# A change to a kernel

A Trainium2 kernel in Tile for eight cores. Each change is traced through the code before it is run; then its result is given, and at the end why.

## The inputs

From the reference program:

~~~python
D_MODEL = 1024
BATCH = 1
SEQ = 512
DEPTH = 2
CTX_LEN = 256
GRID_W = 64
N_HEADS = 16
N_KV_HEADS = 4
HEAD_DIM = 64
GROUP = N_HEADS // N_KV_HEADS
WINDOW = 128
BLOCK = 128
ROPE_BASE = 10000.0
ROPE_AXIS_DIM = HEAD_DIM // 2
GLA_HEADS = 4
GLA_DK = (D_MODEL // 2) // GLA_HEADS
GLA_DV = D_MODEL // GLA_HEADS
GLA_RANK = 16
GLA_NORMALIZER = 16.0
GLA_CHUNK = 64
D_FF = 4 * D_MODEL
N_MOD = 6
EPS = 1e-6
ATT_Q = N_HEADS * HEAD_DIM
ATT_KV = N_KV_HEADS * HEAD_DIM
GLA_K = GLA_HEADS * GLA_DK
GLA_V = GLA_HEADS * GLA_DV
IN_SIZES = (ATT_Q, ATT_KV, ATT_KV, GLA_K, GLA_K, GLA_V, GLA_V, 2 * GLA_RANK, D_MODEL, D_MODEL)
D_IN = ATT_Q + 2 * ATT_KV + 2 * GLA_K + 2 * GLA_V + 2 * GLA_RANK + 2 * D_MODEL
kernel_name = "hybrid_gqa_gla_prefix_dit"
NEG = -1e30
_drawn_inputs = setup_float32
def setup_float32(seed: int = 0) -> dict:
    key = jax.random.key(0)
    ks = jax.random.split(key, 20)
    nrm = lambda k, shape, s: jax.random.normal(k, shape, dtype=jnp.float32) * s
    D = D_MODEL
    return {
        "x": nrm(ks[0], (BATCH, SEQ, D), 1.0),
        "c": nrm(ks[1], (BATCH, D), 1.0),
        "ctx": nrm(ks[2], (BATCH, CTX_LEN, D), 1.0),
        "c_ctx": nrm(ks[3], (D,), 1.0),
        "w_mod": nrm(ks[4], (DEPTH, D, N_MOD * D), 0.5 * D ** -0.5),
        "b_mod": nrm(ks[5], (DEPTH, N_MOD * D), 0.02),
        "g_norm1": 1.0 + nrm(ks[6], (DEPTH, D), 0.1),
        "w_in": nrm(ks[7], (DEPTH, D, D_IN), D ** -0.5),
        "q_gain": 1.0 + nrm(ks[8], (DEPTH, HEAD_DIM), 0.1),
        "k_gain": 1.0 + nrm(ks[9], (DEPTH, HEAD_DIM), 0.1),
        "sink": nrm(ks[10], (DEPTH, N_HEADS), 0.5),
        "w_decay": nrm(ks[11], (DEPTH, 2, GLA_RANK, GLA_K), GLA_RANK ** -0.5),
        "b_decay": nrm(ks[12], (DEPTH, 2, GLA_K), 0.5),
        "gla_gain": 1.0 + nrm(ks[13], (DEPTH, GLA_DV), 0.1),
        "w_branch_attn": nrm(ks[14], (DEPTH, ATT_Q, D), ATT_Q ** -0.5),
        "w_branch_gla": nrm(ks[15], (DEPTH, GLA_V, D), GLA_V ** -0.5),
        "w_out": nrm(ks[16], (DEPTH, D, D), D ** -0.5),
        "g_norm2": 1.0 + nrm(ks[17], (DEPTH, D), 0.1),
        "w_ff1": nrm(ks[18], (DEPTH, D, D_FF), D ** -0.5),
        "w_ff2": nrm(ks[19], (DEPTH, D_FF, D), D_FF ** -0.5),
    }
def setup_float32(seed=0):
    import zlib
    import numpy as np
    out = dict(_drawn_inputs(seed))
    spreads = {}
    factors = {'q_gain': 8.0, 'k_gain': 8.0, 'sink': 8.0, 'gla_gain': 3.615}
    for name, (base, spread) in spreads.items():
        noise = np.random.default_rng([zlib.crc32(name.encode()), seed]).standard_normal(out[name].shape)
        drawn = base * np.exp(spread * noise) if base else spread * noise
        out[name] = jnp.asarray(drawn.astype(out[name].dtype))
    for name, factor in factors.items():
        out[name] = (out[name] * factor).astype(out[name].dtype)
    return out
def setup_inputs():
    return {k: jnp.asarray(v).astype(jnp.bfloat16) for k, v in setup_float32(0).items()}
~~~

## The kernel

This version passes the check below. Parts that the changes do not touch are left out, as marked.

~~~python
import ml_dtypes
import numpy as np
import concourse.bass as bass
from concourse import mybir
from concourse.kernels.custom_comms.mesh import tile_mesh_allgather_device, tile_mesh_alltoall_device
BF = mybir.dt.bfloat16
F16 = mybir.dt.float16
F32 = mybir.dt.float32
AF = mybir.ActivationFunctionType
ALU = mybir.AluOpType
AX = mybir.AxisListType
GROUPS = [list(range(8))]
EPS = 1e-6
ALL8 = ("core_a", "core_b", "hbm")
def input_shard_spec():
    return {
        "x": (None, None, ALL8),
        "ctx": (None, None, ALL8),
        "g_norm1": (None, ALL8),
        "g_norm2": (None, ALL8),
        "gla_gain": (None, "hbm"),
        "sink": (None, ALL8),
# ... lines 23 to 30 left out
def make_consts():
    i = np.arange(128)
    same = (i[:, None] // 64) == (i[None, :] // 64)
    ident = np.eye(128, dtype=np.float32)
    tri_f = ((i[:, None] <= i[None, :]) & same).astype(np.float32)
    tri_b = ((i[:, None] >= i[None, :]) & same).astype(np.float32)
    neg = np.float32(-1e30)
    q, k = i[:, None], i[None, :]
    ms = np.concatenate([np.where(k >= q, 0, neg), np.where(k <= q, 0, neg)], 1)
    mt = np.concatenate([np.where(q >= k, 0, neg), np.where(q <= k, 0, neg)], 1)
    tok = np.arange(512)
    inv = (np.float32(10000.0) ** (-np.arange(16, dtype=np.float32) * np.float32(2.0) / np.float32(32))).astype(np.float32)
    cos = np.zeros((512, 64), np.float32)
    sin = np.zeros((512, 64), np.float32)
    for a, pos in enumerate((tok // 64, tok % 64)):
        ang = pos.astype(np.float32)[:, None] * inv[None, :]
        c, s = np.cos(ang), np.sin(ang)
        cos[:, a * 32:a * 32 + 32] = np.concatenate([c, c], 1)
        sin[:, a * 32:a * 32 + 32] = np.concatenate([-s, s], 1)
    cos = cos.reshape(4, 128, 64).transpose(1, 0, 2).reshape(128, 256)
    sin = sin.reshape(4, 128, 64).transpose(1, 0, 2).reshape(128, 256)
    c16 = np.concatenate([ident, tri_f, tri_b, cos, sin], 1).astype(np.float16)
    cb = np.concatenate([ident, tri_f, tri_b, ms, mt], 1).astype(ml_dtypes.bfloat16)
    return np.ascontiguousarray(c16), np.ascontiguousarray(cb)
class Stream:
    def __init__(self, name, T, v):
        self.name, self.T, self.v = name, T, v
        self.nt, self.nch = T // 128, T // 64
        self.subs = [self]
    def sub(self, t):
        n = self.nt // len(self.subs)
        return self.subs[t // n], t % n
def kernel(tc, ins, outs):
    from contextlib import ExitStack
    with ExitStack() as es:
        build(tc, ins, outs, es)
def build(tc, ins, outs, es):
    nc = tc.nc
    PE, V, S, SP = nc.tensor, nc.vector, nc.scalar, nc.sync
    cst = es.enter_context(tc.sbuf_pool(name="cst", bufs=1))
    wp = es.enter_context(tc.sbuf_pool(name="wp", bufs=1))
    ap_ = es.enter_context(tc.sbuf_pool(name="act", bufs=1))
    tp_ = es.enter_context(tc.sbuf_pool(name="tmp", bufs=1))
    psm = es.enter_context(tc.psum_pool(name="psm", bufs=2))
    pss = es.enter_context(tc.psum_pool(name="pss", bufs=3))
    ppo = es.enter_context(tc.psum_pool(name="ppo", bufs=1))
    pst = es.enter_context(tc.psum_pool(name="pst", bufs=2))
    pid_sp = nc.sync.partition_id()
    pid_v = nc.vector.partition_id()
    pid_s = nc.scalar.partition_id()
    def scoped(fn):
        def run(*a, **k):
            tag = "".join(x.name for x in a if isinstance(x, Stream))
            lay = "".join(str(x) for x in a[:1] if isinstance(x, int))
            with nc.named_scope(fn.__name__ + lay + tag):
                return fn(*a, **k)
        return run
    def T_(pool, shape, dt, name, bufs=None, tag=None):
        kw = {}
        if bufs:
            kw["bufs"] = bufs
        return pool.tile(shape, dt, name=name, tag=tag or name, **kw)
    def mm_tile(shape=None, dt=F32):
        return psm.tile(shape or [128, 512], dt, name="mm", tag="mm")
    def sc_tile(shape=None, dt=F32):
        return pss.tile(shape or [128, 512], dt, name="sc", tag="sc")
    def tp_tile(shape=None, dt=F32):
        return pst.tile(shape or [128, 512], dt, name="tp", tag="tp")
    X = Stream("x", 512, 0)
    C = Stream("c", 256, 1)
    X.subs = [Stream("x0", 256, 0), Stream("x1", 256, 0)]
    SUBS = [C] + X.subs
    SH = Stream("s", 256, 0)
    t16, tbf = make_consts()
    cbf = T_(cst, [128, 896], BF, "cbf")
    c16 = T_(cst, [128, 896], F16, "c16")
    rows = T_(cst, [26, 128], BF, "rows")
    rowsb = T_(cst, [8, 128], BF, "rowsb")
    ones = T_(cst, [128, 2], BF, "ones")
    nc.vector.memset(ones[:], 1.0)
    warm = T_(cst, [128, 2], F32, "warm")
    S.activation(out=warm[:], in_=ones[:], func=AF.Tanh)
    GP = nc.gpsimd
    S.dma_start(out=rows[0:8, :], in_=ins["c"][0].rearrange("(k p) -> k p", p=128))
    S.dma_start(out=rows[8:16, :], in_=ins["c_ctx"].rearrange("(k p) -> k p", p=128))
    S.dma_start(out=rows[16:22, :], in_=ins["b_mod"][0].rearrange("(j e p) -> j e p", e=8, p=128)[:, bass.ds(pid_s, 1), :])
    GP.dma_start(out=rows[22:24, :], in_=ins["g_norm1"][:, :])
    GP.dma_start(out=rows[24:26, :], in_=ins["g_norm2"][:, :])
    SP.dma_start(out=cbf[:, 0:384], in_=nc.inline_tensor(tbf, name="ctb")[:, 0:384])
    xs = {}
    for s, key in ((C, "ctx"), (X, "x")):
        xs[s] = T_(tp_, [128, s.nt, 128], BF, "xs" + s.name, tag="kt0" + s.name)
        SP.dma_start(out=xs[s][:], in_=ins[key][0].rearrange("(t p) c -> p t c", p=128))
    loads = []
    lim = [3]
    SYNC = mybir.DependencyInfo(mybir.DependencyClass.Sync, mybir.DependencyReason.DATA)
    NOSYNC = mybir.DependencyInfo(mybir.DependencyClass.NoSync, mybir.DependencyReason.DATA)
    def wload(out, in_, after=None):
        i = SP.dma_start(out=out, in_=in_)
        if after is not None:
            tc.add_manual_dep(i.ins, after.ins.name, SYNC, reason="load after")
        if len(loads) >= lim[0]:
            tc.add_manual_dep(i.ins, loads[-lim[0]].ins.name, SYNC, reason="bounded weight loads")
        loads.append(i)
    wmod, wtok, wfe, wa, wb, wo, w1, w2 = ({} for _ in range(8))
    def load_mod(l, js):
        src = ins["w_mod"][l].rearrange("(k p) c -> p k c", p=128)
        for j in js:
            wmod[l, j] = T_(wp, [128, 8, 128], BF, "wmod", bufs=6)
            for k in ((0, 8),) if l == 0 else ((0, 4), (4, 8)):
                wload(wmod[l, j][:, k[0]:k[1], :], src[:, k[0]:k[1], bass.ds(pid_sp * 128 + j * 1024, 128)])
    def load_tok(l):
        src = ins["w_in"][l].rearrange("(k p) c -> p k c", p=128)
        wtok[l] = T_(wp, [128, 8, 416], BF, "wtok")
        kv = pid_sp // 2
        for o, n, off in ((0, 128, pid_sp * 128), (128, 64, kv * 64 + 1024), (192, 32, 4608), (224, 64, kv * 64 + 1280),
                          (288, 128, pid_sp * 128 + 2560)):
            wload(out=wtok[l][:, :, o:o + n], in_=src[:, :, bass.ds(off, n)])
    def load_feat(l, after=None):
        src = ins["w_in"][l].rearrange("(k p) c -> p k c", p=128)
        wfe[l] = T_(wp, [128, 5, 8, 128], BF, "wfe")
        kv = pid_sp // 2
        offs = (kv * 128 + 1536, kv * 128 + 2048, pid_sp * 128 + 3584, pid_sp * 128 + 4640, pid_sp * 128 + 5664)
        for j in (1, 0, 2, 3, 4):
            for k in ((0, 8),) if l == 0 else ((0, 4), (4, 8)):
                wload(out=wfe[l][:, j, k[0]:k[1]], in_=src[:, k[0]:k[1], bass.ds(offs[j], 128)], after=after)
    def load_rest(l):
        for d, nm, key in ((wa, "wa", "w_branch_attn"), (wb, "wb", "w_branch_gla"), (wo, "wo", "w_out")):
            d[l] = T_(wp, [128, 8, 128], BF, nm)
            src = ins[key][l].rearrange("(k p) c -> p k c", p=128)
            for k in (0, 4):
                wload(out=d[l][:, k:k + 4], in_=src[:, k:k + 4])
        w1[l] = T_(wp, [128, 8, 512], BF, "w1")
        src = ins["w_ff1"][l].rearrange("(k p) c -> p k c", p=128)
        for k in range(0, 8, 2):
            wload(out=w1[l][:, k:k + 2], in_=src[:, k:k + 2])
        w2[l] = T_(wp, [128, 4, 1024], BF, "w2")
        src = ins["w_ff2"][l].rearrange("(k p) c -> p k c", p=128)
        for k in range(4):
            wload(out=w2[l][:, k:k + 1], in_=src[:, k:k + 1])
    load_mod(0, (1, 0))
    load_tok(0)
    id16 = c16[:, 0:128]
    idb = cbf[:, 0:128]
    trib = [cbf[:, 128:256], cbf[:, 256:384]]
    tri16 = [c16[:, 128:256], c16[:, 256:384]]
    mS = [cbf[:, 384:512], cbf[:, 512:640]]
    mT = [cbf[:, 640:768], cbf[:, 768:896]]
    idf = T_(cst, [128, 128], F32, "idf")
    V.tensor_copy(out=idf[:], in_=idb)
    gain, wd, sink8, cosg, sing, gain16 = ({} for _ in range(6))
    def after(i, anchor):
        tc.add_manual_dep(i.ins, anchor.ins.name, NOSYNC, reason="order")
        return i
    def late_rows():
        S.dma_start(out=rowsb[0:6, :], in_=ins["b_mod"][1].rearrange("(j e p) -> j e p", e=8, p=128)[:, bass.ds(pid_s, 1), :])
        S.dma_start(out=rowsb[6:8, :], in_=ins["gla_gain"][:, :])
        pv = tp_tile([128, 8], BF)
        PE.transpose(pv[:], rowsb[:], idb[0:8, 0:8])
        V.tensor_copy(out=cols[:, 26:34], in_=pv[:])
        V.tensor_scalar(out=gainh[:], in0=cols[:, 32:34], scalar1=0.5, scalar2=None, op0=ALU.mult)
    def layer_consts(l, anchor):
        class Q:
            def __init__(self, e):
                self.e = e
            def __getattr__(self, k):
                return lambda *a, **kw: after(getattr(self.e, k)(*a, **kw), anchor)
        CQ, V = Q(S if l == 0 else GP), Q(nc.vector)
        gain[l] = T_(cst, [128, 192], BF, f"gain{l}")
        CQ.dma_start(out=gain[l][:, 0:128].rearrange("p (h d) -> p h d", h=2), in_=ins["q_gain"][l:l + 1, :].unsqueeze(1).to_broadcast([128, 2, 64]))
        CQ.dma_start(out=gain[l][:, 128:192], in_=ins["k_gain"][l:l + 1, :].to_broadcast([128, 64]))
        wd[l] = T_(cst, [128, 256], BF, f"wd{l}")
        V.memset(wd[l][:], 0.0)
        CQ.dma_start(out=wd[l][64:80, 0:128], in_=ins["w_decay"][l, 0])
        CQ.dma_start(out=wd[l][80:96, 128:256], in_=ins["w_decay"][l, 1])
        CQ.dma_start(out=wd[l][96:97, :].rearrange("p (d c) -> p d c", d=2), in_=ins["b_decay"][l:l + 1])
        sk = T_(cst, [128, 2], BF, f"sk{l}")
        CQ.dma_start(out=sk[:], in_=ins["sink"][l:l + 1, :].to_broadcast([128, 2]))
        sink8[l] = T_(cst, [128, 2], F32, f"sink8_{l}")
        V.tensor_scalar(out=sink8[l][:], in0=sk[:], scalar1=8.0, scalar2=None, op0=ALU.mult)
        gain16[l] = T_(cst, [128, 192], F16, f"g16_{l}")
        V.tensor_copy(out=gain16[l][:], in_=gain[l][:])
        cosg[l] = T_(cst, [128, 4, 192], F16, f"cosg{l}")
        sing[l] = T_(cst, [128, 4, 192], F16, f"sing{l}")
        for h in (0, 2):
            g = gain[l][:, h * 64:h * 64 + 64]
# ... lines 217 to 227 left out
    def rsqrt(t, scale):
        I32 = mybir.dt.int32
        n = 1
        for dim in t.shape[1:]:
            n *= dim
        tv = t[:] if len(t.shape) == 2 else t[:].rearrange("p a b -> p (a b)")
        y = T_(tp_, [128, 16], F32, "rsy", bufs=2)
        u = T_(tp_, [128, 16], F32, "rsu", bufs=2)
        yv, uv = y[:, 0:n], u[:, 0:n]
        V.tensor_scalar(out=tv, in0=tv, scalar1=scale, scalar2=EPS, op0=ALU.mult, op1=ALU.add)
        V.tensor_scalar(out=yv.bitcast(I32), in0=tv.bitcast(I32), scalar1=1, scalar2=None, op0=ALU.arith_shift_right)
        V.tensor_scalar(out=yv.bitcast(I32), in0=yv.bitcast(I32), scalar1=-1.0, scalar2=float(0x5f3759df), op0=ALU.mult, op1=ALU.add)
        for it in range(2):
            V.tensor_tensor(out=uv, in0=yv, in1=yv, op=ALU.mult)
            V.scalar_tensor_tensor(out=uv, in0=uv, scalar=-0.5, in1=tv, op0=ALU.mult, op1=ALU.mult)
            V.scalar_tensor_tensor(out=tv if it == 1 else yv, in0=uv, scalar=1.5, in1=yv, op0=ALU.add, op1=ALU.mult)
    pv = tp_tile([128, 26], BF)
    PE.transpose(pv[:], rows[:], idb[0:26, 0:26])
# ... lines 246 to 249 left out
    th = T_(cst, [128, 16], F32, "th")
    S.activation(out=th[:], in_=hc[:], func=AF.Tanh)
    sc = T_(cst, [128, 16], BF, "scv")
    V.scalar_tensor_tensor(out=sc[:], in0=th[:], scalar=1.0, in1=hc[:], op0=ALU.add, op1=ALU.mult)
    gainh = T_(cst, [128, 2], F32, "gainh")
    mods = {0: {}, 1: {}}
    def compute_mod(l, js):
        with nc.named_scope(f"mod{l}"):
            for j in js:
                pm = tp_tile([128, 2])
                for k in range(8):
                    PE.matmul(pm[:], wmod[l, j][:, k, :], sc[:].rearrange("p (v k) -> p k v", v=2)[:, k, :], start=(k == 0), stop=(k == 7))
                o = T_(cst, [128, 2], F32, f"mod{l}{j}")
                bias = cols[:, 16 + 10 * l + j:17 + 10 * l + j]
                if j in (1, 4):
                    n = j // 3
                    V.tensor_scalar(out=o[:], in0=pm[:], scalar1=bias, scalar2=1.0, op0=ALU.add, op1=ALU.add)
                    V.tensor_scalar(out=o[:], in0=o[:], scalar1=cols[:, 22 + 2 * n + l:23 + 2 * n + l], scalar2=None, op0=ALU.mult)
                elif j == 2:
# ... lines 269 to 272 left out
    def M(l, s, j):
        return mods[l][j][:, s.v:s.v + 1]
    xT = {}
    for s in SUBS:
# ... lines 277 to 281 left out
        V.tensor_copy(out=xT[s][:], in_=p[:])
    def exchange(out, in_, stream, **pat):
        wait_ns = 1500 if out.shape[-1] * out.shape[1] < 512 else 3000
        with tc.collective(replica_groups=GROUPS, shared_outs=[out], sems=1, stream=stream) as cc:
            inc = cc.remote_dma_broadcast_einops(out, in_, remote_sem=cc.sems[0], **pat)
            cc.wait_inc(cc.sems[0], inc, acquire=[out], expected_ns=wait_ns)
    def allgather(out, in_, s):
        exchange(out, in_, s.name, repeat="R p f -> S p R f")
    def alltoall(out, in_, s):
        exchange(out, in_, s.name, rearrange="R p S f -> S p R f")
    def rows_bcast(rstd, s):
        pb = tp_tile([128, s.T])
        for t in range(s.nt):
            PE.matmul(pb[:, t * 128:(t + 1) * 128], rstd[:, t:t + 1].to_broadcast([128, 128]), idf[:], start=True, stop=True)
        return pb
    def tok_stats(s, sq, name):
        pq = tp_tile([128, s.nt])
        for t in range(s.nt):
            PE.matmul(pq[:, t:t + 1], sq[:, t * 128:(t + 1) * 128], ones[:, 0:1], start=True, stop=True)
        ssm = T_(tp_, [128, s.nt], F32, "ssm" + s.name, bufs=2)
        V.tensor_copy(out=ssm[:], in_=pq[:])
        sse = T_(tp_, [128, 8, s.nt], F32, "sse" + s.name, bufs=2)
        allgather(sse[:], ssm[:], s)
        return sse
    def norm_sq(s, x):
        sq = T_(tp_, [128, s.T], BF, "sq" + s.name)
        S.activation(out=sq[:], in_=x[:], func=AF.Square)
        return sq
    def norm_xa(s, x, A):
        xa = T_(tp_, [128, s.T], F32, "xa" + s.name)
        return xa, V.tensor_scalar(out=xa[:], in0=x[:], scalar1=A, scalar2=None, op0=ALU.mult)
    @scoped
    def norm_stats(s, x, A):
        sq = norm_sq(s, x)
        sse = tok_stats(s, sq, "n")
        return norm_xa(s, x, A)[0], sse
    def norm_apply(s, xa, rs, B):
        pb = rows_bcast(rs, s)
        V.tensor_tensor(out=xa[:], in0=xa[:], in1=pb[:], op=ALU.mult)
        hm = T_(tp_, [128, s.T], BF, "hm" + s.name)
        i = V.tensor_scalar(out=hm[:], in0=xa[:], scalar1=B, scalar2=None, op0=ALU.add)
        hh = T_(ap_, [128, 8, s.T], BF, "h" + s.name)
        allgather(hh[:], hm[:], s)
        return hh, i
    @scoped
    def norm_h(s, st, B):
        xa, sse = st
        tot = T_(tp_, [128, s.nt], F32, "tot" + s.name, bufs=2)
        V.tensor_reduce(out=tot[:], in_=sse[:].rearrange("p r t -> p t r"), axis=AX.X, op=ALU.add)
        rsqrt(tot, 1.0 / 1024)
        return norm_apply(s, xa, tot, B)[0]
# ... lines 333 to 341 left out
    def proj_feat(l, s, h, j):
        p = mm_tile([128, s.T])
        for i, u in enumerate(s.subs):
            for k in range(8):
                PE.matmul(p[:, i * u.T:(i + 1) * u.T], wfe[l][:, j, k, :], h[u][:, k, :], start=(k == 0), stop=(k == 7))
        return p
    @scoped
    def qkv(l, s, h, full, u, t0):
        q0 = 0 if full else 128
        nh = 3 if full else 1
        raw = T_(tp_, [128, 2, 224], F32, "raw" + u.name)
        sq = T_(tp_, [128, 2, 192], BF, "qsq" + u.name, tag="qsq" + str(int(u is X.subs[0])))
        for t in range(2):
            p = mm_tile([128, 416])
# ... lines 356 to 361 left out
        ss = T_(tp_, [128, 2, nh], F32, "qss" + u.name)
        V.tensor_reduce(out=ss[:], in_=sq[:, :, q0:192].rearrange("p t (h d) -> p t h d", d=64), axis=AX.X, op=ALU.add)
        rsqrt(ss, 1.0 / 64)
        zn = T_(tp_, [128, 2, 192], F16, "zn" + u.name, tag="zn" + str(int(u is X.subs[0])))
        V.tensor_tensor(out=zn[:, :, q0:192].rearrange("p t (h d) -> p t h d", d=64), in0=rv,
                        in1=ss[:].unsqueeze(3).to_broadcast([128, 2, nh, 64]), op=ALU.mult)
        qr = T_(tp_, [128, 2, 224], F16, "qr" + u.name)
        S.activation(out=qr[:, :, 192:224], in_=raw[:, :, 192:224], func=AF.Copy)
        if s is X:
            t1 = T_(tp_, [128, 2, 192], F16, "rt1")
            V.tensor_tensor(out=t1[:], in0=zn[:], in1=cosg[l][:, t0:t0 + 2], op=ALU.mult)
            t2 = T_(tp_, [128, 2, 192], F16, "rt2")
            v4 = lambda a: a.rearrange("p t (g f i) -> p (t g) f i", f=2, i=16)
            for f in range(2):
                V.tensor_tensor(out=v4(t2[:])[:, :, f, :], in0=v4(zn[:])[:, :, 1 - f, :], in1=v4(sing[l][:, t0:t0 + 2])[:, :, f, :], op=ALU.mult)
            V.tensor_tensor(out=qr[:, :, 0:192], in0=t1[:], in1=t2[:], op=ALU.add)
        else:
            V.tensor_tensor(out=qr[:, :, q0:192], in0=zn[:, :, q0:192],
                            in1=gain16[l][:, q0:192].unsqueeze(1).to_broadcast([128, 2, 192 - q0]), op=ALU.mult)
        pk = tp_tile([96, 256], F16)
        for t in range(2):
            PE.transpose(pk[:, t * 128:(t + 1) * 128], qr[:, t, 128:224], id16)
        V.tensor_copy(out=KT[s][0:96, t0 * 128:t0 * 128 + 256], in_=pk[:])
        if full:
            pq = tp_tile([128, 256], F16)
            for t in range(2):
                PE.transpose(pq[:, t * 128:(t + 1) * 128], qr[:, t, 0:128], id16)
# ... lines 389 to 391 left out
    def attention(l, s, QT):
        mxs, kls = {}, {}
        for u in s.subs:
            mx = T_(tp_, [128, 3, 2, 2], F32, "mx", bufs=3)
            mxs[u] = mx
            for bb in range(2):
                b = s.subs.index(u) * 2 + bb
                kts = []
                if s is X:
                    lo, hi = max(b - 1, 0), min(b + 2, 4)
                    kts = [(X, t) for t in range(lo, hi)]
                    n = (hi - lo) * 128
                    for hh in range(2):
                        p = sc_tile()
                        PE.matmul(p[:, 0:n], QT[:, b, hh, :], KT[X][:, lo * 128:hi * 128], start=True, stop=False)
                        if b > 0:
                            PE.matmul(p[:, 0:128], idb, mS[0], start=False, stop=(b == 3))
                        if b < 3:
                            PE.matmul(p[:, n - 128:n], idb, mS[1], start=False, stop=True)
                        V.reduce_max(out=mx[:, 1, bb, hh:hh + 1], in_=p[:, 0:n], axis=AX.X)
                kls[b] = kts + [(C, 0), (C, 1)]
                p = sc_tile([128, 2, 256])
                for hh in range(2):
                    PE.matmul(p[:, hh, :], QT[:, b, hh, :], KT[C][:, :], start=True, stop=True)
                V.reduce_max(out=mx[:, 0, bb, :], in_=p[:], axis=AX.X)
        return mxs, kls
    @scoped
    def att_out(l, s, QT, mk, us):
        mxs, kls = mk
        res = {}
        for u in us:
            mx = mxs[u]
            nm = T_(tp_, [128, 2, 2], BF, "nm", bufs=2)
            skb = sink8[l][:].unsqueeze(1).to_broadcast([128, 2, 2])
            V.tensor_tensor(out=mx[:, 0], in0=mx[:, 0], in1=skb, op=ALU.max)
            if s is X:
                V.tensor_tensor(out=mx[:, 0], in0=mx[:, 0], in1=mx[:, 1], op=ALU.max)
            V.tensor_scalar(out=nm[:], in0=mx[:, 0], scalar1=-1.0, scalar2=None, op0=ALU.mult)
            V.tensor_tensor(out=mx[:, 2], in0=nm[:], in1=skb, op=ALU.add)
            esk = T_(tp_, [128, 2, 2], F32, "esk", bufs=2)
            S.activation(out=esk[:], in_=mx[:, 2], func=AF.Exp, scale=0.125)
            po = ppo.tile([128, 4, 128], F32, name="po", tag="po")
            for bb in range(2):
                b = s.subs.index(u) * 2 + bb
                kts = kls[b]
                PT = T_(tp_, [128, 6, 256], BF, "PT", bufs=2)
                for i in range(0, len(kts), 2):
                    grp = kts[i:i + 2]
                    p = sc_tile([128, 2, 256])
                    for g, (ks, t) in enumerate(grp):
                        PE.matmul(p[:, g, :], KT[ks][:, t * 128:(t + 1) * 128], QT[:, b].rearrange("p h q -> p (h q)"), start=True, stop=False)
                        m = None
                        if ks is X and t == b - 1:
                            m = mT[0]
                        if ks is X and t == b + 1:
                            m = mT[1]
                        if m is not None:
                            PE.matmul(p[:, g, :].rearrange("p (h q) -> p h q", h=2), idb, m.unsqueeze(1).to_broadcast([128, 2, 128]), start=False, stop=False)
                        for hh in range(2):
                            PE.matmul(p[:, g, hh * 128:(hh + 1) * 128], nm[:, bb, hh:hh + 1].to_broadcast([128, 128]), idb, start=False, stop=(hh == 1))
                    S.activation(out=PT[:, i:i + len(grp), :], in_=p[:, 0:len(grp), :], func=AF.Exp, scale=0.125)
                for hh in range(2):
                    for i, (ks, t) in enumerate(kts):
                        PE.matmul(po[:, 2 * bb + hh, 0:65], PT[:, i, hh * 128:(hh + 1) * 128], VG[ks][:, t, 63:128], start=(i == 0), stop=(i == len(kts) - 1))
            rc = T_(tp_, [128, 4], F32, "rc", bufs=2)
            V.tensor_tensor(out=rc[:].unsqueeze(2), in0=po[:, :, 0:1], in1=esk[:].rearrange("p b h -> p (b h)").unsqueeze(2), op=ALU.add)
            V.reciprocal(rc[:], rc[:])
            on = T_(tp_, [128, 4, 64], BF, "on", bufs=2)
            V.tensor_tensor(out=on[:], in0=po[:, :, 1:65], in1=rc[:].unsqueeze(2).to_broadcast([128, 4, 64]), op=ALU.mult)
            pt = tp_tile([128, 256], BF)
            for bb in range(2):
                PE.transpose(pt[:, bb * 128:(bb + 1) * 128], on[:, 2 * bb:2 * bb + 2, :].rearrange("p h d -> p (h d)"), idb)
            At = T_(tp_, [128, u.T], BF, "At" + u.name)
            V.tensor_copy(out=At[:], in_=pt[:])
            res[u] = T_(ap_, [128, 8, u.T], BF, "A" + u.name)
            allgather(res[u][:], At[:], u)
        return res
    lnst = {}
    def tanh(out, in_):
        i = S.activation(out=out, in_=in_, func=AF.Tanh, scale=0.5)
        tc.add_manual_dep(i.ins, lnst["last"].ins.name, NOSYNC, reason="table order")
    @scoped
    def gla_z(l, s, g16, t0):
        pz = sc_tile([128, 2, 256])
        for t in range(2):
            PE.matmul(pz[:, t, :], KT[s][:, (t0 + t) * 128:(t0 + t + 1) * 128], wd[l][:], start=True, stop=True)
        lnst["last"] = S.activation(out=g16[:, t0:t0 + 2, :], in_=pz[:], func=AF.Softplus, scale=-1.0)
    @scoped
    def gla_prep(l, s, h, full, g16):
        pk = proj_feat(l, s, h, 1)
        gk = T_(tp_, [128, s.T], BF, "gk" + s.name)
        S.activation(out=gk[:], in_=pk[:], func=AF.Copy)
        if full:
            pq = proj_feat(l, s, h, 0)
            gq = T_(tp_, [128, s.T], BF, "gq" + s.name)
            S.activation(out=gq[:], in_=pq[:], func=AF.Copy, scale=float(128 ** -0.5))
        r = dict(qin=[None, None], kin=[None, None], ktok=[None, None], dl=[None, None])
        for d in range(2):
            pb = sc_tile([128, s.T])
            for t in range(s.nt):
                PE.matmul(pb[:, t * 128:(t + 1) * 128], g16[:, t, d * 128:(d + 1) * 128], tri16[d], start=True, stop=True)
            dl = T_(tp_, [128, s.nch], F32, f"dl{d}" + s.name)
            S.activation(out=dl[:].unsqueeze(2), in_=pb[:].rearrange("p (c k) -> p c k", k=64)[:, :, (63 if d == 0 else 0):(64 if d == 0 else 1)], func=AF.Exp, scale=-1.0 / 16)
            em = T_(tp_, [128, s.T], BF, "em" + s.name)
            S.activation(out=em[:], in_=pb[:], func=AF.Exp, scale=1.0 / 16)
            if full:
                ep = T_(tp_, [128, s.T], BF, "ep" + s.name)
                S.activation(out=ep[:], in_=pb[:], func=AF.Exp, scale=-1.0 / 16)
                qin = T_(tp_, [128, s.T], BF, f"qin{d}" + s.name)
                V.tensor_tensor(out=qin[:], in0=gq[:], in1=ep[:], op=ALU.mult)
# ... lines 502 to 510 left out
        return r
    class GState:
        pass
    @scoped
    def gla_states(l, s, r, gs):
        for d in range(2):
            order = list(range(s.nch)) if d == 0 else list(range(s.nch - 1, -1, -1))
            pks = [(sc_tile if d == 0 else mm_tile)([128, s.nt, 128]) for _ in range(2)]
            for hf in range(2):
                for t in range(s.nt):
                    PE.matmul(pks[hf][:, t, :], r["ktok"][d][hf * 64:hf * 64 + 64, t * 128:(t + 1) * 128],
                              VG[s][hf * 64:hf * 64 + 64, t, 128:256], start=True, stop=True)
            for n, c in enumerate(order):
                kv = pks[c % 2][:, c // 2, :]
                U = T_(tp_, [128, 128], F32, f"U{d}", bufs=4)
                if gs.U[d] is None:
                    V.tensor_copy(out=U[:], in_=kv)
                else:
                    V.scalar_tensor_tensor(out=U[:], in0=gs.U[d][:], scalar=gs.dl[d], in1=kv, op0=ALU.mult, op1=ALU.add)
                gs.Sb[(s, d, c)] = gs.cur[d]
                dlc = r["dl"][d][:, c:c + 1]
                if not (s is X and n == s.nch - 1):
                    Sb = T_(tp_, [128, 128], BF, f"Sb{d}_{s.name}{c}")
                    S.activation(out=Sb[:], in_=U[:], func=AF.Copy, scale=dlc)
                    gs.cur[d] = Sb
                gs.U[d], gs.dl[d] = U, dlc
    @scoped
    def gla_out(l, s, h, r, gs):
        aT = [None, None]
        for d in range(2):
            pa = sc_tile([128, s.nt, 128])
            for t in range(s.nt):
                sl = slice(t * 128, (t + 1) * 128)
                PE.matmul(pa[:, t, :], r["kin"][d][:, sl], r["qin"][d][:, sl], start=True, stop=True)
            aT[d] = T_(tp_, [128, s.nt, 128], BF, f"aT{d}" + s.name)
            V.tensor_tensor(out=aT[d][:], in0=pa[:], in1=trib[d].unsqueeze(1).to_broadcast([128, s.nt, 128]), op=ALU.mult)
# ... lines 547 to 549 left out
        sil = T_(tp_, [128, s.T], BF, "sil" + s.name)
        V.scalar_tensor_tensor(out=sil[:], in0=tg[:], scalar=1.0, in1=pg[:], op0=ALU.add, op1=ALU.mult)
        po = tp_tile([128, s.T])
        for t in range(s.nt):
            sl = slice(t * 128, (t + 1) * 128)
            ops = []
            for d in range(2):
                ops.append((po[:, sl], VG[s][:, t, 128:256], aT[d][:, t, :]))
            for d in range(2):
                for hf in range(2):
# ... lines 560 to 572 left out
    def gla_send(l, s, st):
# ... lines 574 to 580 left out
        for i, u in enumerate(s.subs):
            G = T_(tp_, [128, u.T], BF, "G" + u.name, tag="hm" + u.name)
# ... lines 583 to 588 left out
    def gates(l, s, h):
        ts = []
        for j in (3, 4):
            p = proj_feat(l, s, h, j)
            t = T_(tp_, [128, s.T], BF, f"gt{j}" + s.name)
            tanh(t[:], p[:])
            ts.append(t)
        return ts
    @scoped
    def branch(l, s, A, G, gt):
# ... lines 599 to 607 left out
        Y = T_(ap_, [128, 8, s.T], BF, "Y" + s.name)
# ... lines 609 to 630 left out
    def ff_bias(l):
        with nc.named_scope(f"ffb{l}"):
            sh = T_(cst, [128, 2], BF, "shs")
            V.tensor_copy(out=sh[:], in_=mods[l][3][:])
            sa = T_(cst, [128, 8, 2], BF, "sha")
            allgather(sa[:], sh[:], SH)
            return sa
    def ff_bias2(l, sa):
        with nc.named_scope(f"ffb{l}"):
            p = tp_tile([128, 4, 2])
            for f in range(4):
                for k in range(8):
                    PE.matmul(p[:, f, :], w1[l][:, k, f * 128:(f + 1) * 128], sa[:, k, :], start=(k == 0), stop=(k == 7))
            shift2[l] = T_(cst, [128, 4, 2], F32, f"shift2_{l}")
            V.tensor_copy(out=shift2[l][:], in_=p[:])
# ... lines 646 to 678 left out
    def ff_sum(l, s, rcv):
        nonlocal mark
        p = mm_tile([128, s.T])
        for r in range(8):
            PE.matmul(p[:], idb, rcv[:, r, :], start=(r == 0), stop=(r == 7))
        x2 = T_(ap_, [128, s.T], F32, "xT" + s.name, bufs=2)
        mark = V.scalar_tensor_tensor(out=x2[:], in0=p[:], scalar=M(l, s, 5), in1=xT[s][:], op0=ALU.mult, op1=ALU.add)
        xT[s] = x2
# ... lines 687 to 701 left out
    st, h = {}, {}
    ALLS = Stream("a", 768, 0)
# ... lines 704 to 715 left out
    load_feat(0, after=last)
    SP.dma_start(out=c16[:], in_=nc.inline_tensor(t16, name="ct16")[:, :])
    SP.dma_start(out=cbf[:, 384:896], in_=nc.inline_tensor(tbf, name="ctb2")[:, 384:896])
# ... lines 719 to 721 left out
    def post_steps(l, s, A, G, gt):
        Y = branch(l, s, A, G, gt)
# ... lines 724 to 732 left out
        st = norm_stats(s, xT[s], M(1, s, 1))
        yield
        h[s] = norm_h(s, st, M(1, s, 0))
    def split(g):
        return {u: [t[:, i * 256:(i + 1) * 256] for t in g] for i, u in enumerate(X.subs)}
    def newstate():
        gs = GState()
        gs.U, gs.dl, gs.cur, gs.Sb = [None, None], [None, None], [None, None], {}
        return gs
    g16, gp, A, G, gt, st = {}, {}, {}, {}, {}, {}
    QT = QTt
    x0, x1 = X.subs
    def inproj(l, s, u, full):
        t0 = 2 * s.subs.index(u)
        qkv(l, s, h, full, u, t0)
        if t0 == 0:
            g16[s] = T_(tp_, [128, s.nt, 256], F16, "g16" + s.name)
        gla_z(l, s, g16[s], t0)
    gs = newstate()
    inproj(0, C, C, True)
    inproj(0, X, x0, True)
    inproj(0, X, x1, True)
    gp[C] = gla_prep(0, C, h, True, g16[C])
    mkC = attention(0, C, QT[C])
    gla_states(0, C, gp[C], gs)
    A.update(att_out(0, C, QT[C], mkC, [C]))
    gp[X] = gla_prep(0, X, h, True, g16[X])
    late_rows()
    compute_mod(0, (2, 3, 4, 5))
# ... lines 762 to 774 left out
    G.update(gla_send(0, X, stX))
    gt.update(split(gates(0, X, h)))
    lim[0] = 2
    load_mod(1, range(6))
    load_tok(1)
    load_feat(1)
    next(pc)
    p0 = post_steps(0, x0, A[x0], G[x0], gt[x0])
    p1 = post_steps(0, x1, A[x1], G[x1], gt[x1])
    next(p0)
    compute_mod(1, range(6))
    next(p1)
    next(pc)
    next(p0)
    next(pc, None)
    layer_consts(1, mark)
    next(p1)
    gs = newstate()
    sa = ff_bias(1)
    next(p0)
    next(p1)
    load_rest(1)
    next(p0)
    inproj(1, C, C, False)
    next(p1)
    next(p0, None)
    gp[C] = gla_prep(1, C, h, False, g16[C])
    gla_states(1, C, gp[C], gs)
    next(p1, None)
    inproj(1, X, x0, True)
    inproj(1, X, x1, True)
    gp[X] = gla_prep(1, X, h, True, g16[X])
    mkX = attention(1, X, QT[X])
    gla_states(1, X, gp[X], gs)
    A.update(att_out(1, X, QT[X], mkX, [x0]))
    stX = gla_out(1, X, h, gp[X], gs)
    A.update(att_out(1, X, QT[X], mkX, [x1]))
    gt.update(split(gates(1, X, h)))
    G.update(gla_send(1, X, stX))
    ff_bias2(1, sa)
    p0 = post_steps(1, x0, A[x0], G[x0], gt[x0])
    p1 = post_steps(1, x1, A[x1], G[x1], gt[x1])
    for _ in range(4):
        next(p0, None)
        next(p1, None)
~~~

## The check

Each version is built for the chip and then run in the instruction-level simulator with its race detector on. The run must end, and the outputs must be finite and agree with the reference within bounds. A version can fail by a data race, a semaphore race, a deadlock, NaN or inf, wrong values, a read of memory that it has not written, or a refusal by the build. The simulator fills memory that was never written with NaN and refuses most reads of bytes that still belong to an earlier tile. Tile gives a tile its slot at its first write; tiles of one tag take their slots in the order in which the code first writes them, while other ready work may be reordered; a deadlock over slots is found when the kernel is built.

## Change 1, to the kernel above

~~~diff
--- before.py
+++ after.py
@@ -52,6 +52,204 @@
     c16 = np.concatenate([ident, tri_f, tri_b, cos, sin], 1).astype(np.float16)
     cb = np.concatenate([ident, tri_f, tri_b, ms, mt], 1).astype(ml_dtypes.bfloat16)
     return np.ascontiguousarray(c16), np.ascontiguousarray(cb)
+class Planner:
+    SYNC = mybir.DependencyInfo(mybir.DependencyClass.Sync, mybir.DependencyReason.DATA)
+    NOSYNC = mybir.DependencyInfo(mybir.DependencyClass.NoSync, mybir.DependencyReason.DATA)
+    SIZE = {BF: 2, F16: 2, F32: 4, mybir.dt.int32: 4, mybir.dt.uint32: 4}
+    def __init__(self, tc):
+        self.tc, self.nc = tc, tc.nc
+        self.slots, self.extra, self.psum = {}, [], set()
+    def tile(self, t, pool, tag, bufs, psum=False):
+        name = t[:].tensor.name
+        self.slots.setdefault((pool, tag), (bufs, []))[1].append(name)
+        if psum:
+            self.psum.add(name)
+        return t
+    def dep(self, later, earlier):
+        self.tc.add_manual_dep(later.ins, earlier.ins.name, self.SYNC, reason="plan")
+        self.extra.append((later.ins.name, earlier.ins.name))
+    def regions(self, args):
+        out = []
+        for a in args:
+            ap = getattr(a, "bass_ap", None)
+            if ap is None or not hasattr(a, "ap"):
+                continue
+            name = ap.tensor.name
+            sz = self.SIZE.get(a.dtype, 4)
+            pat = [tuple(x) for x in ap.ap]
+            off = ap.offset if isinstance(ap.offset, int) else None
+            n = 1
+            for st, c in pat[1:]:
+                n *= c
+            if off is None or pat[0][0] <= 0:
+                out.append((name, 0, 128, 0, 1 << 30, n, sz))
+                continue
+            row = pat[0][0]
+            c0 = off % row
+            ext = sum(st * (c - 1) for st, c in pat[1:]) + 1
+            out.append((name, off // row, off // row + pat[0][1], c0 * sz, (c0 + ext) * sz, n, sz))
+        return out
+    def cost(self, i, kind, rd, wr):
+        n = max([r[5] for r in wr + rd] or [1])
+        if kind == "InstMatmult":
+            n = rd[-1][5] if len(rd) > 1 else n
+            n = wr[0][5]
+            c = max(n / 2.0 + 3, 28)
+            return c * 4 if any(r[6] == 4 for r in rd) else c
+        if "DMACopy" in kind:
+            return 60
+        if i.engine == mybir.EngineType.Activation:
+            return 45 + 0.86 * n
+        ps = any(r[0] in self.psum for r in rd)
+        wide = ps or any(r[6] == 4 for r in rd if r[5] > 1)
+        if kind == "InstMemset":
+            return 20 + n * 0.6
+        if kind == "InstReciprocal":
+            return 60 + 6.4 * n
+        if "is_scalar_tensor_tensor=True" in i.concise():
+            return 68 + 1.2 * n
+        if kind in ("InstTensorTensor", "InstTensorReduce"):
+            return 65 + n * (1.05 if wide or kind == "InstTensorReduce" else 0.53)
+        return 65 + n * (1.05 if ps else 0.8 if wide else 0.5)
+    def run(self):
+        E = mybir.EngineType
+        L = []
+        for i in self.nc.cur_bb.bb.instructions:
+            k = type(i).__name__
+            if i.engine in (E.PE, E.DVE, E.Activation, E.SP, E.Pool) and (
+                    k.startswith("Inst") and k not in ("InstRegisterAlu", "InstTensorLoad")):
+                L.append((i, k))
+        N = len(L)
+        pred = [dict() for _ in range(N)]
+        index = {i.name: x for x, (i, _) in enumerate(L)}
+        acc, used = {}, {}
+        dur, lat, eng, net = [0.0] * N, [0.0] * N, [None] * N, [0.0] * N
+        trig, table = {}, [None] * N
+        tokens, waits, sem = {}, [], None
+        for x, (i, k) in enumerate(L):
+            rd, wr = self.regions(i.ins), self.regions(i.outs)
+            eng[x] = i.engine
+            if k.startswith("InstRemoteDMA"):
+                ready = {r[0] for r in rd} == {r[0] for r in wr}
+                dur[x] = 60 if ready else 120
+                if ready:
+                    rd, lat[x] = [], 650
+                    trig[wr[0][0]] = x
+                    sem = i.concise().split("remote_sem_name=")[1].split()[0]
+                    for w in (tokens.get(sem), waits[-8] if len(waits) >= 8 else None):
+                        if w is not None:
+                            pred[x][w] = 1
+                else:
+                    b = max(r[5] * r[6] for r in wr) * 128
+                    net[x], lat[x] = b / 360.0, 1500
+                    for r in wr:
+                        if r[0] in trig:
+                            pred[x][trig[r[0]]] = 1
+            elif k == "InstRemoteWaitInc":
+                dur[x] = 0
+                tokens[sem] = x
+                waits.append(x)
+            elif "DMACopy" in k:
+                dur[x], lat[x] = 60, 1900
+                r = (wr or rd)[0]
+                run = 2 * 64 if not rd or not wr else 512
+                b = r[5] * r[6] * (r[2] - r[1])
+                net[x] = b / 330.0
+            else:
+                dur[x] = self.cost(i, k, rd, wr)
+                lat[x] = {E.PE: 170, E.DVE: 130, E.Activation: 190}[i.engine]
+            if k == "InstActivation":
+                f = i.concise().split("ActivationFunctionType.")[1].split()[0]
+                table[x] = 1 if f == "Softplus" else 0 if f in ("Exp", "Tanh") else None
+            for w, rs in ((0, rd), (1, wr)):
+                for r in rs:
+                    for (y, yw, p0, p1, b0, b1) in acc.get(r[0], ()):
+                        if y != x and r[0] in self.psum and eng[y] == eng[x]:
+                            pred[x].setdefault(y, 2 if not (w or yw) else 1)
+                        elif (w or yw) and y != x:
+                            if r[0] in self.psum or (p0 < r[2] and r[1] < p1 and b0 < r[4] and r[3] < b1):
+                                pred[x][y] = 1
+            for w, rs in ((0, rd), (1, wr)):
+                for r in rs:
+                    acc.setdefault(r[0], []).append((x, w, r[1], r[2], r[3], r[4]))
+                    used.setdefault(r[0], []).append(x)
+        for bufs, names in self.slots.values():
+            for n in range(bufs, len(names)):
+                old, new = used.get(names[n - bufs], []), used.get(names[n], [])
+                for y in new:
+                    for z in old:
+                        if z != y:
+                            pred[y][z] = 1
+            for a, b in zip(names, names[1:]):
+                if used.get(a) and used.get(b):
+                    pred[used[b][0]].setdefault(used[a][0], 2)
+        for a, b in self.extra:
+            pred[index[a]][index[b]] = 1
+        last = {}
+        for x in range(N):
+            if eng[x] == E.SP or (eng[x] == E.Activation and "DMACopy" in L[x][1]):
+                if (eng[x], "q") in last:
+                    pred[x][last[eng[x], "q"]] = 2
+                last[eng[x], "q"] = x
+        succ = [[] for _ in range(N)]
+        for x in range(N):
+            for y in pred[x]:
+                assert y < x, (L[x][0].name, L[y][0].name)
+                succ[y].append(x)
+        tail = [0.0] * N
+        for x in range(N - 1, -1, -1):
+            own = dur[x] + net[x] + lat[x]
+            tail[x] = own + max([tail[y] for y in succ[x]] or [0])
+        import heapq
+        need = [len(p) for p in pred]
+        at = [0.0] * N
+        free = {e: 0.0 for e in (E.PE, E.DVE, E.Activation, E.SP, E.Pool)}
+        pend = {e: [] for e in free}
+        cur, netfree = 0, 0.0
+        order = {e: [] for e in free}
+        for x in range(N):
+            if not need[x]:
+                pend[eng[x]].append(x)
+        left = N
+        while left:
+            best = None
+            for e, c in pend.items():
+                if not c:
+                    continue
+                t = max(free[e], min(at[x] for x in c))
+                cand = [x for x in c if at[x] <= t + 1e-9]
+                x = max(cand, key=lambda v: (tail[v] - (4000 if table[v] not in (None, cur) else 0), -v))
+                if best is None or t < best[0]:
+                    best = (t, e, x)
+            t, e, x = best
+            pend[e].remove(x)
+            d = dur[x]
+            if table[x] is not None and table[x] != cur:
+                cur = table[x]
+                d += 1283
+            free[e] = t + d
+            end = t + d
+            if net[x]:
+                start = max(end + 300, netfree)
+                netfree = end = start + net[x]
+            done = end + lat[x]
+            order[e].append(x)
+            left -= 1
+            for y in succ[x]:
+                c = done
+                if pred[y][x] == 2:
+                    c = t + d
+                elif eng[y] == e and not net[x]:
+                    c = t + d + (0 if e == E.PE else 60)
+                at[y] = max(at[y], c)
+                need[y] -= 1
+                if not need[y]:
+                    pend[eng[y]].append(y)
+        for e in (E.PE, E.DVE, E.Activation):
+            o = [x for x in order[e] if L[x][1] != "InstRemoteWaitInc"]
+            for a, b in zip(o, o[1:]):
+                self.tc.add_manual_dep(L[b][0], L[a][0].name, self.NOSYNC, reason="plan order")
+        self.total = max(free.values())
 class Stream:
     def __init__(self, name, T, v):
         self.name, self.T, self.v = name, T, v
@@ -75,6 +273,7 @@
     pss = es.enter_context(tc.psum_pool(name="pss", bufs=3))
     ppo = es.enter_context(tc.psum_pool(name="ppo", bufs=1))
     pst = es.enter_context(tc.psum_pool(name="pst", bufs=2))
+    plan = Planner(tc)
     pid_sp = nc.sync.partition_id()
     pid_v = nc.vector.partition_id()
     pid_s = nc.scalar.partition_id()
@@ -89,13 +288,13 @@
         kw = {}
         if bufs:
             kw["bufs"] = bufs
-        return pool.tile(shape, dt, name=name, tag=tag or name, **kw)
+        return plan.tile(pool.tile(shape, dt, name=name, tag=tag or name, **kw), id(pool), tag or name, bufs or 1)
     def mm_tile(shape=None, dt=F32):
-        return psm.tile(shape or [128, 512], dt, name="mm", tag="mm")
+        return plan.tile(psm.tile(shape or [128, 512], dt, name="mm", tag="mm"), "psm", "mm", 2, True)
     def sc_tile(shape=None, dt=F32):
-        return pss.tile(shape or [128, 512], dt, name="sc", tag="sc")
+        return plan.tile(pss.tile(shape or [128, 512], dt, name="sc", tag="sc"), "pss", "sc", 3, True)
     def tp_tile(shape=None, dt=F32):
-        return pst.tile(shape or [128, 512], dt, name="tp", tag="tp")
+        return plan.tile(pst.tile(shape or [128, 512], dt, name="tp", tag="tp"), "pst", "tp", 2, True)
     X = Stream("x", 512, 0)
     C = Stream("c", 256, 1)
     X.subs = [Stream("x0", 256, 0), Stream("x1", 256, 0)]
@@ -128,9 +327,9 @@
     def wload(out, in_, after=None):
         i = SP.dma_start(out=out, in_=in_)
         if after is not None:
-            tc.add_manual_dep(i.ins, after.ins.name, SYNC, reason="load after")
+            plan.dep(i, after)
         if len(loads) >= lim[0]:
-            tc.add_manual_dep(i.ins, loads[-lim[0]].ins.name, SYNC, reason="bounded weight loads")
+            plan.dep(i, loads[-lim[0]])
         loads.append(i)
     wmod, wtok, wfe, wa, wb, wo, w1, w2 = ({} for _ in range(8))
     def load_mod(l, js):
@@ -180,7 +379,6 @@
     V.tensor_copy(out=idf[:], in_=idb)
     gain, wd, sink8, cosg, sing, gain16 = ({} for _ in range(6))
     def after(i, anchor):
-        tc.add_manual_dep(i.ins, anchor.ins.name, NOSYNC, reason="order")
         return i
     def late_rows():
         S.dma_start(out=rowsb[0:6, :], in_=ins["b_mod"][1].rearrange("(j e p) -> j e p", e=8, p=128)[:, bass.ds(pid_s, 1), :])
@@ -430,7 +628,7 @@
             V.tensor_tensor(out=mx[:, 2], in0=nm[:], in1=skb, op=ALU.add)
             esk = T_(tp_, [128, 2, 2], F32, "esk", bufs=2)
             S.activation(out=esk[:], in_=mx[:, 2], func=AF.Exp, scale=0.125)
-            po = ppo.tile([128, 4, 128], F32, name="po", tag="po")
+            po = plan.tile(ppo.tile([128, 4, 128], F32, name="po", tag="po"), "ppo", "po", 1, True)
             for bb in range(2):
                 b = s.subs.index(u) * 2 + bb
                 kts = kls[b]
@@ -469,7 +667,6 @@
     lnst = {}
     def tanh(out, in_):
         i = S.activation(out=out, in_=in_, func=AF.Tanh, scale=0.5)
-        tc.add_manual_dep(i.ins, lnst["last"].ins.name, NOSYNC, reason="table order")
     @scoped
     def gla_z(l, s, g16, t0):
         pz = sc_tile([128, 2, 256])
@@ -817,3 +1014,5 @@
     for _ in range(4):
         next(p0, None)
         next(p1, None)
+    plan.run()
+    print("PLAN", plan.total)
~~~

### Trace

1. The diff, hunk by hunk.
 - `class Planner` is new. It records tiles, reads the traced instructions, models a schedule, and at the end adds NoSync edges.
 - `plan = Planner(tc)` is placed after the pools.
 - `T_`, `mm_tile`, `sc_tile` and `tp_tile` wrap the same `pool.tile` calls in `plan.tile`, with buffer counts 2, 3 and 2 for the PSUM tags. `po` is wrapped with count 1.
 - `wload` uses `plan.dep`, which keeps the same Sync edge and also logs it.
 - `after` and `tanh` lose their NoSync edges.
 - `plan.run()` and a print come last.
 - No shape, semaphore, pool size or operand is altered, and no engine instruction is added.

2. `plan.tile` reads `t[:].tensor.name`, appends it under `(pool, tag)` and returns `t`. The counts match the pools: `psm` 2, `pss` 3, `ppo` 1, `pst` 2. For `T_`, `bufs or 1` matches the `cst`, `wp`, `act` and `tmp` pools, each built with `bufs=1`. The key `id(pool)` keeps pools apart. Space is unchanged.

3. `wload`: the first layer has `lim[0]` = 3. Loads 0 to 2 get no bound. Load 3 gets `plan.dep(i, loads[-3])`, which is load 0, as before. After `lim[0] = 2` the partner is `loads[-2]`. `index[a]` needs both instructions in `L`. Loads are on SP, an accepted engine. `last` comes from lines left out. The Sync edge class is the old one, so no wait is lost here.

4. Removed edges. Does any data protection go with them? `after` used `NOSYNC` with reason "order", and `tanh` used `NOSYNC` with reason "table order". Neither carried a wait. `gain[1]`, `wd[1]` and the others have their own writers before `inproj(1, ...)`, and tile tracking orders readers after them. The `tanh` order only grouped Softplus apart from Tanh. The Trainium skill's ScalarE page says a load is placed before every activation that needs one, so a different order costs table loads and not values. `tanh` assigns `i` and does not use it, which is harmless. `lnst` is still written by `gla_z`.

5. What `run` emits: for each of PE, DVE and Activation, `for a, b in zip(o, o[1:])` adds a NoSync edge from each instruction to the one planned before it. Those edges can only remove freedom. They cannot create a race, because dependency waits are still emitted for data. The remaining question is a cycle between plan order and true dependencies, or an exception inside the planner.

6. Exceptions: `assert y < x` demands that every modelled predecessor was traced earlier. Slot edges use `names[n - bufs]`, so all uses of the old tile must precede all uses of the new one in trace order. Trials:
 - `mx`, bufs 3: the order is C, x0, x1, then layer 1's x0, x1. The fourth follows C's last use in `att_out(0, C, ...)`, and the fifth follows layer 0's x0 tile. Holds.
 - `wmod`, bufs 6: twelve tiles, and layer 1's `load_mod(1, range(6))` comes after `compute_mod(0, (2, 3, 4, 5))`. The first two belong to earlier code. Holds as far as printed.
 - `wtok` and `wfe`, bufs 1: `load_tok(1)` and `load_feat(1)` follow `gates(0, X, h)`. The C gates of layer 0 are in lines left out.
 - `U{d}`, bufs 4: a chain reads only the previous `U`, so the use of tile n-4 is over.

7. Does `load_rest(1)` precede layer 0's use of `w2`? Three `next` calls have advanced each of `p0` and `p1` by then. The visible end of `post_steps` is `norm_stats`, `yield`, `norm_h`; five calls to each exhaust the generators, so `norm_stats` sits in the fourth segment. The feed-forward matmuls must lie in an earlier segment or in the fourth's hidden start. The placement of the load fits the third. Part of `post_steps` is left out, so this cannot be settled further.

8. Second slot clause: `zip(names, names[1:])` wants first uses in tile() order. In `gla_states`, `pks` makes two tiles, then `for hf in range(2)` writes hf 0 before hf 1. `G` shares `hm` with `norm_apply`, where each `hm` is written at once. `attention` makes `mx` per `u` and writes it in the same trip. `p`, `pb` and `po` are each written right after creation. The order agrees.

9. Cycles over slots: Tile assigns slots at first write, in code order per tag. The model holds the same order as edge 2, and each new tile waits for every old user as edge 1. A plan that respects both is a topological order, so the appended chains agree with slot release. `sc` with 3 slots: in `gla_states` d = 0 holds two and the third stays free; d = 1 takes `mm` tiles. The model makes a later `sc` use wait for all three-back users.

10. Is data tracking in the model weaker than the true one? SBUF conflicts compare partition and byte ranges, using a bounding interval, with strided views widened. For PSUM, a cross-engine pair counts `elif (w or yw)` without a range test. Two reads by different engines get no edge. The Tile description serializes same-bank pairs of two engines, reads among them, so such a pair may carry a true edge in trace order. A cycle would need the later read planned ahead of something that the other engine's earlier read awaits.

11. Which PSUM tiles have readers on both engines? `pb` in `gla_prep` is read by ACT in the printed lines. `po` in `att_out`, `pks` and `pa` are DVE's. `pg` feeds `sil` on DVE; `tg` also feeds `sil`, and a tanh reading `pg` would already be ordered before it. `p` in `qkv` is consumed in lines left out, so the cross-read case cannot be shown there. The question stays a risk and not a finding.

12. Collectives: the ready signal is recognised by equal read and write names. It takes a dependency on `tokens.get(sem)` and on `waits[-8]`. The data DMA takes one on `trig[wr[0][0]]`. The wait is recorded with its regions, and `acquire=[out]` names the buffer, so readers follow it. `InstRemoteWaitInc` is dropped from emitted chains, and neither Pool nor SP gets a chain. The program is the same on all cores, and the model uses no core number, so the order matches everywhere.

13. Reordering hazards on PE: accumulation groups in one tile keep trace order, since same-engine PSUM pairs get an edge 1 when either writes. In `attention`, `p[:, 0:n]` with start=True stays ahead of the mask matmuls. The skill's PSUM page warns that a `first_mm` clears bits over the whole bank and written quadrants; groups within one tile therefore stay serial, and two live tiles never share a bank. The values of sums are kept.

14. Weighing: races and wrong values are closed by unchanged data dependencies. Ranked by what would be met first, an assertion in `run` comes ahead of a build-time cycle from the read-read gap in step 10. Neither is shown by printed lines. The riskiest new element is the total order per engine, and `if z != y: pred[y][z] = 1` together with the first-use edges closes its slot side. The forecast is a pass with moderate confidence.

Verdict before the run: it passes the check (chance of passing: 64 in 100).

### Result

The version passed the check.

## Why change 1 passed

A near version deadlocked:

~~~text
concourse.bass_interp.DeadlockException: Deadlock detected!
Tile wa_2131 (needed by I-2132, InstDMACopy from kernel.py::328) is waiting for a slot of tag 'wa' (without tag= or offset=, a tile's tag is its name) of pool 'wp' (bufs=1); all of that tag's slots are held by wa_337.
Tile sc_1625 (needed by I-1626, InstMatmult from kernel.py::867) is waiting for a slot of tag 'sc' (without tag= or offset=, a tile's tag is its name) of pool 'pss' (bufs=3); all of that tag's slots are held by sc_1595, sc_1605, sc_1615.
If the tiles on a line above must be live at the same time, raise bufs= for their tag or give some of them another tag.
[cut]
~~~

From that version to this one:

~~~diff
--- before.py
+++ after.py
@@ -168,5 +168,5 @@
                             pred[x].setdefault(y, 2 if not (w or yw) else 1)
                         elif (w or yw) and y != x:
-                            if (p0 < r[2] and r[1] < p1 and b0 < r[4] and r[3] < b1):
+                            if r[0] in self.psum or (p0 < r[2] and r[1] < p1 and b0 < r[4] and r[3] < b1):
                                 pred[x][y] = 1
             for w, rs in ((0, rd), (1, wr)):
~~~

The easiest place to break is the planner's model of PSUM. At the end `run` chains PE, DVE and Activation by "plan order" edges, so its plan must respect every wait that Tile itself draws. Tile serializes any two engines' accesses to one bank within a tensor, whatever the bytes.

The line that matches this is `if r[0] in self.psum or (p0 < r[2] and r[1] < p1 and b0 < r[4] and r[3] < b1):`, reached when `(w or yw)` holds. The near version lacks `r[0] in self.psum or`, so a write and a read at disjoint bytes of one PSUM tile got no edge.

`gla_states` shows the shape: PE writes `pks[hf][:, t, :]` for every `t`, while DVE reads only `pks[c % 2][:, c // 2, :]`. The near planner could place that DVE read ahead of PE's writes for other `t`. Tile's own wait of that read for all of PE's writes could then close a cycle with the chains, and slots in it are never released. The message fits: all three `sc` slots are held by `sc_1595`, `sc_1605` and `sc_1615`, and `wa_2131` waits for `wa_337`. `gla_states` is only an example of such a pair: the message does not name the pair, and its matmult at `kernel.py::867` falls in lines left out.

The deadlock was found when the kernel was built, so the near version never ran.

On a chip. No chip run of this version is shown, and a pass in the simulator leaves that open.

The trace in hindsight. The forecast was right. Step 10 decided it: it read the missing range test correctly, but pursued only read-read pairs and not the write-read pairs that the PSUM clause orders.

Step 9 is false: "A plan that respects both is a topological order, so the appended chains agree with slot release". The near version has both slot clauses and deadlocked; the bank edges are needed too. Step 14 repeats the error where it says that the slot edge and the first-use edges close the slot side.

Step 8 is false on "`po` are each written right after creation": in `att_out` the score matmuls and Exp of the first block come before the first write to `po`.

Steps 6, 7, 8 and 11 lean on left-out lines. The pass settles that no assertion fired and no build-time cycle arose, including from the read-read gap.

To carry over. When a change adds a total order per engine from its own dependency model, check that the model has every wait the framework draws, including bank-level PSUM waits between a write and a read of disjoint bytes.
